# A change to a kernel

A Trainium2 kernel in raw Bass. Each change is traced through the code before it is run; then its result is given, and at the end why.

## The inputs

From the reference program:

~~~python
D_MODEL = 1024
BATCH = 1
SEQ = 256
DEPTH = 2
HEAD_DIM = 64
N_HEADS = D_MODEL // HEAD_DIM
MOBA_HEADS = N_HEADS // 2
DIL_HEADS = N_HEADS - MOBA_HEADS
MOBA_BLOCK = 256
MOBA_TOPK = 3
MOBA_QCHUNK = 16
DIL_PAIRS = ((128, 1), (512, 4), (2048, 16))
DIL_BLOCK = 128
NSA_HEADS = N_HEADS
NSA_GROUPS = 4
NSA_HPG = NSA_HEADS // NSA_GROUPS
NSA_CMP_LEN = 32
NSA_CMP_STRIDE = 16
NSA_CMP_HIDDEN = 2 * HEAD_DIM
NSA_SEL_BLOCK = 64
NSA_SEL_TOPN = 16
NSA_WINDOW = 512
NSA_WIN_BLOCK = 128
NSA_QCHUNK = 32
NSA_FORCE = 1.0e6
REL_BUCKETS = 32
REL_MAX_DIST = 2048
FFN_HIDDEN = -((-8 * D_MODEL) // (3 * 256)) * 256
PLE_DIM = 256
N_EVEN = (DEPTH + 1) // 2
N_ODD = DEPTH // 2
RMS_EPS = 1e-6
ATTN_SCALE = HEAD_DIM ** -0.5
F32 = jnp.float32
N_HEADS_2 = 8
N_KV_HEADS = 2
ATTN_WIDTH = N_HEADS_2 * HEAD_DIM
KV_WIDTH = N_KV_HEADS * HEAD_DIM
WINDOW = 128
BLOCK = 128
ROPE_DIM = HEAD_DIM // 4
ROPE_THETA = 500000.0
CONV_WIDTH = D_MODEL - ATTN_WIDTH
CONV_K = 3
N_EXPERT_GROUPS = 4
def setup_inputs(seed=0):
    out = dict(first_inputs(seed))
    for name, value in second_inputs(seed + 1).items():
        if name != "x":
            out[name + "_2"] = value
    return out
def setup_inputs(seed=0):
    import zlib
    import numpy as np
    out = dict(_drawn_inputs(seed))
    spreads = {}
    factors = {'norm_mix': 5.418,
     'norm_ffn': 2.821,
     'norm_ple': 8.0,
     'qn_moba': 8.0,
     'kn_moba': 8.0,
     'qn_dil': 8.0,
     'kn_dil': 8.0,
     'qn_nsa': 8.0,
     'kn_cmp': 8.0,
     'kn_slc': 8.0,
     'kn_win': 8.0,
     'cmp_k_pos': 7.999,
     'cmp_k_b1': 8.0,
     'cmp_k_b2': 8.0,
     'cmp_v_b1': 8.0,
     'cmp_v_b2': 5.48,
     'attn_sink_2': 8.0,
     'norm_attn_out_2': 4.325,
     'norm_conv_out_2': 4.967,
     'norm_ffn_2': 3.546,
     'b_router_group_2': 5.258,
     'b_router_expert_2': 4.737,
     'norm_final_2': 2.731}
    for name, (base, spread) in spreads.items():
        noise = np.random.default_rng([zlib.crc32(name.encode()), seed]).standard_normal(out[name].shape)
        drawn = base * np.exp(spread * noise) if base else spread * noise
        out[name] = jnp.asarray(drawn.astype(out[name].dtype))
    for name, factor in factors.items():
        out[name] = (out[name] * factor).astype(out[name].dtype)
    return out
~~~

## The kernel

This version passes the check below. Parts that the changes do not touch are left out, as marked.

~~~python
from contextlib import ExitStack
import concourse.bass as bass
from concourse import mybir
import numpy as np
F32 = mybir.dt.float32
F32R = mybir.dt.float32r
I32 = mybir.dt.int32
ALU = mybir.AluOpType
ACT = mybir.ActivationFunctionType
AX = mybir.AxisListType.X
P = 128
S = 256
NT = S // P
D = 1024
KC = D // P
# ... lines 16 to 25 left out
NE, NEG = 32, 4
DE = 512
W = 64
NS = 2 * S
NSP = NS + W
# ... lines 31 to 33 left out
JOBS = NE + NS // W
EPS = 1e-6
OFF = -1.0e30
# ... lines 37 to 42 left out
C_ID, C_TRI, C_I512, C_I32, C_I4, C_VALID, C_COS, C_SIN, C_SEL, C_W = 0, 128, 256, 768, 800, 804, 805, 821, 837, 897
def view(ap, off, dims):
    return bass.AP(tensor=ap.tensor, offset=ap.offset + off, ap=[list(ap.ap[0])] + [list(d) for d in dims])
def build(nc, A, out):
    ctx = ExitStack()
    with ctx:
# ... lines 49 to 76 left out
        xw = sb("xw", [P, KC, W])
        wr = sb("wr", [P, 2, KC, NEG + NE])
        cst = sb("cst", [P, C_W])
        ones = sb("ones", [P, P])
# ... lines 81 to 98 left out
        tab = sb("tab", [1, 2 * JOBS + 1], I32)
        pb = [ctx.enter_context(nc.psum_tensor(f"pb{i}", [P, 512], F32)) for i in range(8)]
# ... lines 101 to 103 left out
        ident = cst[:, C_ID:C_ID + P]
        tri = cst[:, C_TRI:C_TRI + P]
# ... lines 106 to 118 left out
        def probs(g, jb, wide):
# ... lines 120 to 122 left out
            if i == 5:
                return xw[:].rearrange("p k s -> p (k s)")[:, 0:3 * P]
# ... lines 125 to 138 left out
        hidp = xw[0:2].rearrange("p k s -> p (k s)").rearrange("p (v c) -> p v c", v=2)
# ... lines 140 to 149 left out
        xsT = qkv[:, 0:KC * NSP].rearrange("p (k s) -> p k s", k=KC)
        gslot = rms[:, 152:156]
        def y_slots(half):
            return parts[:, (SPL0[2] + 1 + half) % SPL, :, :]
        hidf = hidT[:, :, :, :].rearrange("p a b s -> p (a b s)")
        wrs = hidf[:, 0:KC * 2 * (NEG + NE)].rearrange("p (k i n) -> p k i n", k=KC, i=2)
        sel = hidf.rearrange("p (t s) -> p t s", t=NT)
        diag = [xs[:, 1, 2 * P + P * t:2 * P + P * (t + 1)] for t in range(NT)]
        rrow, rrow2 = (xw[:].rearrange("p k s -> p (k s)")[:, S * i:S * (i + 1)] for i in range(2))
        gsc = xs[:, 0, 0:512].rearrange("p (a b) -> p a b", a=2)
        gsel = qkf[:, 2560:3584].rearrange("p (t s) -> p t s", t=NT)
        rt = qkf[:, 0:2048]
# ... lines 162 to 168 stand in the diff
        gfin = qkf[:, 0:D]
        x_loaded = sem("x_loaded")
        par_loaded = sem("par_loaded")
        cst_loaded = sem("cst_loaded")
        rel_loaded = sem("rel_loaded")
        arrived = [[sem(f"arrived{g}_{i}") for i in range(RAW)] for g in (0, 1, 3)]
        arrived = [arrived[0], arrived[1], arrived[0], arrived[2]]
        hi_done = {g: sem(f"hi_done{g}") for g in (0, 2)}
        lo_done = {g: sem(f"lo_done{g}") for g in (0, 2)}
        used = [sem(f"used{g}") for g in range(4)]
# ... lines 179 to 209 left out
        pos_ready, tab_done, sel_done = sem("pos_ready"), sem("tab_done"), sem("sel_done")
        ga_ready, xsT_a, xsT_v = sem("ga_ready"), sem("xsT_a"), sem("xsT_v")
        gct_ready, gct_done = sem("gct_ready"), sem("gct_done")
        cx_done, yt_v, op_ready2 = sem("cx_done"), sem("yt_v"), sem("op_ready2")
        xw_ready, ys_done, gs_done, us_done, gt_ready, yt2_ready = ([sem(f"{n}{i}") for i in range(2)] for n in (
            "xw_ready", "ys_done", "gs_done", "us_done", "gt_ready", "yt2_ready"))
# ... lines 216 to 218 left out
        job_ready, job_cols = sem("job_ready"), sem("job_cols")
# ... lines 220 to 236 left out
        PJ = []
# ... lines 238 to 244 left out
        OPW, FFW, PLW, CMPW, CVW = {}, {}, {}, {}, {}
# ... lines 246 to 250 left out
        def add_ffn(f):
            gate, up, down = [], [], []
            for q in range(NQ + 1):
                if q < NQ:
                    gate.append(add(0, kcols(A["w_ffn_gate"][f], q * S, S), KC, S))
                if q:
                    down.append(add(0, A["w_ffn_down"][f][(q - 1) * S:q * S, :].rearrange("(k p) n -> p k n", p=P), 2, D))
                if q < NQ:
                    up.append(add(0, kcols(A["w_ffn_up"][f], q * S, S), KC, S))
            FFW[f] = (gate, up, down)
# ... lines 261 to 287 left out
        def gate_up(j):
            q0 = 2 if isinstance(j, int) and j == 0 else 0
            return [(q0 + 2 * m + hf, m, hf) for m in range(2) for hf in range(2)]
        def down_at(last):
            return 0 if last else 4
# ... lines 293 to 297 left out
        NEXT = {0: (0, PJ[0][0][0]), 1: (0, FFW[0][0][0]), 2: (0, PLW[0][0]), 3: (0, PJ[PJ_AT[1]][0][0]), 4: (0, FFW[1][0][0]),
# ... lines 299 to 303 left out
        TPN = [8 if kind != "attn2" else 4 for kind, _ in TP]
        def tp_chunks(m):
            return sum(TPN[:m])
        def tp_turned(m):
            return sum(4 for kind, _ in TP[:m] if kind == "norm")
# ... lines 309 to 322 left out
        def head_list(layer):
# ... lines 324 to 331 left out
            elif layer == 1:
# ... lines 333 to 349 left out
        def step_list(layer):
            wide = layer >= 2
            out_steps = []
            for pair in range(HEADS2 // 2 if wide else NH // 2):
                for br in range(2 if layer == 1 else 1):
                    z = Step()
                    z.pair, z.br, z.wide = pair, br, wide
                    z.first, z.last = br == 0, br == (1 if layer == 1 else 0)
# ... lines 358 to 361 left out
                    for jb in range(2):
# ... lines 363 to 368 left out
                        elif layer == 1:
# ... lines 370 to 392 left out
        def root(key, wait, col, n, width, parts=P):
# ... lines 394 to 437 left out
        def jobs_work():
            return rt[0:NE, 1024:1024 + JOBS], rt[0:NE, 1088:1088 + JOBS], rt[0:NE, 1150:1151]
        block = ctx.enter_context(nc.Block())
        @block.sync
        def _(sp):
            sp.dma_start(h[:], A["x"][0].rearrange("(t p) d -> p t d", p=P)).then_inc(x_loaded, 16)
            def load(seg, i):
                dst, src, place, _, _ = stream[seg][i]
                if i >= RAW:
                    sp.wait_ge(lo_done[seg], i - RAW + 1)
                elif seg:
                    sp.wait_ge(used[1], at(more, 6, i - RAW + 1))
                sp.dma_start(dst, src).then_inc(arrived[seg][place], 16)
            ws = [[A[n][l] for n in ("w_expert_gate_2", "w_expert_up_2", "w_expert_down_2")] for l in range(2)]
            def load_job(l, j, e, q, m, hf):
                if isinstance(j, int) and 6 * j - 2 + q < RAW:
                    sp.wait_ge(lo_done[2 * l], len(stream[2 * l]) - RAW + 6 * j - 2 + q + 1)
                else:
                    sp.wait_ge(used[2 * l + 1], at(j, 6, q - 7))
# ... lines 457 to 461 left out
            def expert(j):
                return sp.value_load(tab[0:1, bass.ds(j, 1)], min_val=0, max_val=NE - 1)
            for l in range(2):
# ... lines 465 to 467 left out
                for q, m, hf in gate_up(0):
                    load_job(l, 0, 0, q, m, hf)
                sp.wait_ge(tab_done, l + 1)
                more = sp.value_load(tab[0:1, 2 * JOBS:2 * JOBS + 1], min_val=NS // W - 2, max_val=JOBS - 2)
                def step(j):
                    e, e1 = expert(at(j, 1, 0)), expert(at(j, 1, -1))
                    for q, m, hf in gate_up(j):
                        load_job(l, j, e, q, m, hf)
                    for hf in range(2):
                        load_job(l, j, e1, down_at(False) + hf, 2, hf)
                step(1)
                with sp.Fori(0, more) as j:
                    step(j)
                e1 = expert(at(more, 1, -1))
                for hf in range(2):
                    load_job(l, more, e1, down_at(True) + hf, 2, hf)
# ... lines 484 to 487 left out
        def _(pool):
# ... lines 489 to 500 left out
            for r, (wait, col, n, parts_n, width) in enumerate(ROOTS):
# ... lines 502 to 543 left out
                else:
                    nc.gpsimd.tensor_scalar(a, a, float(width * EPS), None, ALU.add).then_inc(pch, 1)
# ... lines 546 to 548 left out
        def _(act):
            act.dma_start(cst[:], A["consts"]).then_inc(cst_loaded, 16)
# ... lines 551 to 556 left out
            def split_to(seg, n):
                while split[seg] < min(n, len(stream[seg])):
                    k = split[seg]
                    _, _, place, there, (kk, nn) = stream[seg][k]
                    act.wait_ge(arrived[seg][place], there)
                    if k >= SPL:
                        act.wait_ge(used[seg], k - SPL + 1)
                    elif seg and k:
                        act.wait_ge(op_ready2, 2 * k)
                    nc.scalar.activation(parts[:, (SPL0[seg] + k) % SPL, 0, 0:kk * nn], raw[:, place, 0:kk * nn],
                                         ACT.Copy).then_inc(hi_done[seg], 1)
# ... lines 568 to 576 left out
            def evac_half(n, half):
# ... lines 578 to 580 left out
                for c in range(4 * half, 4 * half + 4):
# ... lines 582 to 584 left out
                    nc.scalar.activation(xT[:, 0, c, :], src, ACT.Copy, scale=gT[:, col + c:col + c + 1]).then_inc(xT_a, 1)
            def turned(n):
                seg, first = NEXT[n] if n in NEXT else (0, 0)
                if n in NEXT:
                    split_to(seg, first + 1)
                evac_half(n, 0)
                if n in NEXT:
                    split_to(seg, first + 2)
                evac_half(n, 1)
                squares(n)
                if n in NEXT:
                    split_to(seg, first + SPL)
            def rows(n, b):
                act.wait_ge(row_ready, ROWS_AT[n] + 1)
                nc.scalar.activation(rrow, b[:, 0:S], ACT.Copy).then_inc(row_done, 1)
                if n >= 6:
                    nc.scalar.activation(rrow2, b[:, 0:S], ACT.Square).then_inc(row_done, 1)
            def evac_proj(layer, hi):
                seg = SEG[layer]
                for g in range(PJ_AT[layer], hi):
# ... lines 605 to 608 left out
                    if n == 48:
                        act.wait_ge(used[seg], halves[1] + 1)
                        nc.scalar.activation(gate_t, pb[2][0:n, 0:S], ACT.Copy).then_inc(win_a, 1)
# ... lines 612 to 615 left out
                    nc.scalar.activation(d, x, ACT.Copy, scale=rstd(N_PROJ[layer], 0)).then_inc(pj_a, 1)
# ... lines 617 to 632 left out
            def compress_in():
                for b in range(4):
                    act.wait_ge(cT_ready, 1)
                    kv, g = b // 2, 2 * (b % 2)
                    for odd, rows in enumerate((slice(0, HD), slice(HD, P))):
                        nc.scalar.activation(win_part(rows, kv, 0, g), win_rows(pb[4 + b], odd), ACT.Copy).then_inc(cT_rounded, 1)
                nc.scalar.activation(posr[:, :, 0, :], g2T[:, H_POS:HEAD_ROWS].rearrange("p (v l) -> p v l", v=2), ACT.Copy)\
                    .then_inc(cT_rounded, 1)
            def evac_heads(layer):
                for z, (_, dst, gain) in enumerate(QT[layer]):
                    g = QT_AT[layer] + z
                    if z // 2 % 2 == 0:
                        act.wait_ge(qt_ready, g // 2 + 1)
                        src = head_bank(layer, z)[:, S * (z % 2):S * (z % 2 + 1)]
                        if gain is None:
                            i = nc.scalar.activation(dst, src, ACT.Copy)
                        else:
                            i = nc.scalar.activation(dst, src, ACT.Copy, scale=g2T[:, gain:gain + 1])
                        i.then_inc(qt_a, 1)
            def pair_hi(layer, i):
# ... lines 653 to 655 left out
                if layer < 2:
                    nc.scalar.activation(xT[:, 0, c, :], src, ACT.Copy).then_inc(xT_a, 1)
                else:
                    l = layer - 2
                    nc.scalar.activation(asq[:, S * c:S * (c + 1)], src, ACT.Square).then_inc(half_sq, 1)
                    nc.scalar.activation(oT[0][:, c, :], src, ACT.Copy,
                                         scale=gT[:, G_ATT + 4 * l + c:G_ATT + 4 * l + c + 1]).then_inc(xT_a, 1)
            def turned_probs(layer, i):
# ... lines 664 to 667 left out
                if u.quarter is not None:
                    nc.scalar.activation(cmpPT[:, 0:P], pb[2][:, 3 * P:4 * P], ACT.Copy)
                w = 2 * S if u.wide else 3 * P
                nc.scalar.activation(probsT(g, 0, u.wide), pb[2][:, 0:w], ACT.Copy).then_inc(pt_a, 1)
            def exps(layer, i):
                u, g = ST[layer][i], ST_AT[layer] + i
                if u.quarter is not None:
# ... lines 675 to 679 left out
                    for hq in range(4):
                        ins = nc.scalar.activation(cmpV[c % 2][hq][32 * hq:32 * hq + NCMP, :], cmpk[0:NCMP, 1, c, :],
                                                   ACT.Copy)
# ... lines 683 to 707 left out
            def ffn(f):
                gate, up, down = FFW[f]
                for q in range(NQ):
# ... lines 711 to 713 left out
                    split_to(0, down[q] + 1)
# ... lines 715 to 717 left out
            def transpose_p(f):
                act.wait_ge(p_ready, f + 1)
                act.wait_ge(used[0], FFW[f][2][-1] + 1)
                nc.scalar.activation(hidT[:, :, 0, :], pb[5][:].rearrange("p (a b) -> p a b", a=2), ACT.Copy)\
# ... lines 722 to 727 left out
            def ple(f):
# ... lines 729 to 731 left out
                for c in range(2):
                    for t in range(NT):
                        if t:
                            act.wait_ge(used[0], PLW[f][1][c][1] + 1)
# ... lines 736 to 777 left out
            def moe(l):
# ... lines 779 to 781 left out
                nc.scalar.activation(wrs[:, :, 0, :], wr[:, l, :, :], ACT.Copy).then_inc(wr_rounded, 1)
                turned(n)
                act.wait_ge(rstd_done, ROOT_AT[("norm", n)])
                for t in range(NT):
                    nc.scalar.activation(xsp[:, 0, D * t:D * (t + 1)], h[:, t, :], ACT.Copy, scale=rstd(n, t))\
                        .then_inc(xs_rounded, 1)
                act.wait_ge(rt_x, 2 * l + 1)
                nc.scalar.activation(rt[:, 112:120], rt[:, 112:120], ACT.Exp).then_inc(rt_e, 1)
                act.wait_ge(rt_x, 2 * l + 2)
                nc.scalar.activation(rt[:, 364:366], rt[:, 364:366], ACT.Exp).then_inc(rt_e, 1)
                for k in range(0, KC, 2):
                    act.wait_ge(ga_ready, KC * l + k + 1)
                    if k == 4:
# ... lines 795 to 807 stand in the diff
                    act.wait_ge(used[seg], at(j, 6, q - 1))
                    nc.scalar.activation(dst, pb[bank][:], ACT.Copy).then_inc(done[l], 1)
                def first_parts(j, back, m, dst):
                    act.wait_ge(gt_ready[l], at(j, 2, m + 1 - 2 * back))
                    nc.scalar.activation(dst.rearrange("p (k s) -> p k s", k=4),
                                         pb[2 + m][:].rearrange("p (k i s) -> p k i s", k=4, i=2)[:, :, 0, :],
                                         ACT.Copy).then_inc(eg_first[l], 1)
                def tanh(j, back):
                    act.wait_ge(g_added[l], at(j, 1, 1 - back))
                    nc.scalar.activation(ea, eg, ACT.Tanh, scale=0.5).then_inc(eth_done[l], 1)
                def results(j, back):
                    act.wait_ge(used[seg], at(j, 6, -2 if back == 2 else 0))
                    for c in range(2):
                        nc.scalar.activation(ys[:, 512 * c:512 * (c + 1)], pb[4 + c][:], ACT.Copy).then_inc(ys_done[l], 1)
                def to_slots(j, back):
                    s0 = act.value_load(tab[0:1, bass.ds(at(j, 1, JOBS - back), 1)], min_val=0, max_val=NS)
                    for b in range(2):
                        act.wait_ge(yt2_ready[l], at(j, 2, b + 1 - 2 * back))
                        nc.scalar.activation(ysT[:, 4 * b:4 * b + 4, bass.ds(s0, W)],
                                             pb[6 + b][:].rearrange("p (k i s) -> p k i s", k=4, i=2)[:, :, 0, :],
                                             ACT.Copy).then_inc(y_first[l], 1)
# ... lines 829 to 835 stand in the diff
                        first_parts(j, 1, 0, eg)
                        first_parts(j, 1, 1, eu)
                        tanh(j, 1)
                    if later:
                        to_slots(j, 2)
                    products(j, gs, gs_done, 0, g1)
                    products(j, us, us_done, 1, u1)
                step(0)
                step(1)
                with act.Fori(0, more) as j:
                    step(j)
# ... lines 847 to 855 left out
                for i in range(8):
                    act.wait_ge(yt_ready, 8 * l + i + 1)
                    nc.scalar.activation(y_slots(i // 4)[:, 0, 512 * (i % 4):512 * (i % 4 + 1)], pb[4 + i % 4][:], ACT.Copy,
# ... lines 859 to 866 left out
            for f in range(2):
# ... lines 868 to 874 left out
                if f == 0:
# ... lines 876 to 881 left out
                    for kv in range(2):
                        act.wait_ge(used[0], CMPW[kv] + 1)
                        nc.scalar.activation(hidw[0:NWIN, kv, :], pb[kv][0:NWIN, 0:2 * P], ACT.Copy).then_inc(win_a, 1)
                        nc.scalar.activation(hidp[:, kv, :], pb[2 + kv][0:2, 0:2 * P], ACT.Copy).then_inc(win_a, 1)
# ... lines 886 to 898 left out
        def _(pe):
            mm = nc.tensor.matmul
# ... lines 901 to 904 left out
            def setup_rest():
                pe.wait_ge(rel_loaded, 48)
                mm(pb[6][0:NH, :], relb[:], oneh, start=True, stop=True).then_inc(set_ready, 1)
# ... lines 908 to 910 left out
            def three(out_ap, x, w, k, kw, xcols, wcols, first, last, flip=False):
                for n, (i, j) in enumerate(((0, 0), (1, 0), (0, 1))):
                    a, b = x[:, i, k, xcols], w[j][:, kw, wcols]
                    ins = mm(out_ap, b if flip else a, a if flip else b, start=first and n == 0, stop=last and n == 2)
# ... lines 915 to 929 left out
            def rows(n, b):
                pe.wait_ge(diag_done, 2 * ROWS_AT[n] + 2)
                for t in range(NT):
                    ins = mm(b[:, P * t:P * (t + 1)], ones[:], diag[t], start=True, stop=True)
# ... lines 934 to 936 left out
            def project(layer, m):
# ... lines 938 to 940 left out
                for g in range(PJ_AT[layer], PJ_AT[layer] + (6 if layer < 2 else 2)):
                    halves, n, _ = PJ[g]
                    if n == 48:
                        pe.wait_ge(pj_a, g - 1)
                        for hf, s in enumerate(halves):
# ... lines 946 to 949 left out
                            ins.then_inc(used[seg], 1)
                        continue
                    for hf, s in enumerate(halves):
# ... lines 953 to 956 left out
                        for t in range(NT):
# ... lines 958 to 964 left out
                            if t:
                                ins.then_inc(used[seg], 1)
                            elif hf:
# ... lines 968 to 983 left out
            def heads(layer, z0=0, z1=16):
                for z, (src, _, _) in list(enumerate(QT[layer]))[z0:z1]:
# ... lines 986 to 997 left out
            def scores(layer, i):
# ... lines 999 to 1004 left out
                for t in range(NT):
                    for jb in range(2):
                        ins = mm(banks[jb][:, u.c0[t]:u.c0[t] + u.nk[t]], u.q[jb][t], u.k[jb][t], start=True, stop=True)
                        if t and u.quarter is None:
                            ins.then_inc(s_ready, 1)
                if u.quarter is not None:
                    pe.wait_ge(cmpT_done, 1)
                    for t in range(NT):
                        for pr in range(2):
                            ins = mm(banks[t][:, 3 * P + 64 * pr:3 * P + 64 * (pr + 1)],
                                     qk[:, u.pair + pr, P * t:P * (t + 1)], cmpT[:, u.quarter, :], start=True, stop=True)
                        ins.then_inc(s_ready, 1)
            def values(layer, i):
# ... lines 1018 to 1021 left out
                if u.first and u.pair >= 2:
                    pe.wait_ge(xT_v, tp_chunks(M_ATT[layer]) + u.pair - 1)
                pt = [probsT(g, jb, u.wide) for jb in range(2)]
                for kb in range(NT):
                    q0 = 0 if kb == 0 or u.wide else P
                    for jb in range(2):
                        ins = mm(o[HD * jb:HD * (jb + 1), q0:S], u.v[jb][kb], pt[jb][:, S * kb:S * kb + S - q0],
                                 start=(u.first and kb == 0), stop=(u.last and kb == 1))
                if layer == 1 and u.first:
                    pe.wait_ge(cv_ready, u.pair // 2 + 1)
                    for jb in range(2):
                        ins = mm(o[HD * jb:HD * (jb + 1), 0:S], cmpV[u.pair // 2 % 2][u.h[jb] % 4], cmpPT,
# ... lines 1034 to 1091 left out
            def pair_products(l, kk):
                k, seg = 2 + l, SEG[2 + l]
                pe.wait_ge(xT_v, tp_chunks(M_ATT[k]) + kk + 1)
                for c in range(2):
# ... lines 1096 to 1100 left out
                    for t in range(NT):
                        b = pb[4 + 2 * c + t][:]
                        for n, (i, j) in enumerate(((0, 0), (1, 0), (0, 1))):
                            ins = mm(b, oT[i][:, kk, P * t:P * (t + 1)], w[j][:, kk, :], start=(kk == 0 and n == 0),
                                     stop=(kk == 3 and n == 2))
                    if kk == 3:
                        ins.then_inc(used[seg], 1)
            def out_proj(k, m, n_out):
                wait_xT(m)
                seg = SEG[k]
                for c in range(2):
                    for hf, s in enumerate(OPW[k][c]):
                        pe.wait_ge(lo_done[seg], s + 1)
                        w = both(seg, s)
                        for t in range(NT):
# ... lines 1116 to 1119 left out
                            if t:
                                ins.then_inc(used[seg], 1)
                            elif hf:
# ... lines 1123 to 1125 left out
            def out_proj2(l):
# ... lines 1127 to 1129 left out
                for c in range(2):
# ... lines 1131 to 1135 left out
                    for t in range(NT):
# ... lines 1137 to 1139 left out
                        if t:
                            ins.then_inc(used[seg], 1)
# ... lines 1142 to 1145 left out
            def ffn(f, m):
                gate, up, down = FFW[f]
                n_in = 3 * f + 1
                def into(kind, q, s, k0=0, k1=KC, js=(0, 1)):
# ... lines 1150 to 1154 left out
                    if k1 == KC:
                        ins.then_inc(used[0], 1)
                def product(q, j, t, c):
                    w = both(0, down[q - 1])
                    for n, (i, p) in enumerate(((0, 0), (1, 0), (0, 1))):
                        ins = mm(pb[2 * c + t][:], hidT[:, j, i, P * t:P * (t + 1)],
# ... lines 1161 to 1171 left out
                for q in range(1, NQ + 1):
# ... lines 1173 to 1179 left out
                    pe.wait_ge(lo_done[0], down[q - 1] + 1)
# ... lines 1181 to 1192 left out
                    ins.then_inc(used[0], 1)
# ... lines 1194 to 1202 left out
            def p_proj(f):
# ... lines 1204 to 1207 left out
                for c in range(2):
                    for t in range(NT):
                        for k in range(2):
                            for n, (i, p) in enumerate(((0, 0), (1, 0), (0, 1))):
                                ins = mm(pb[4 + 2 * c + t][:], hidT[:, k, i, P * t:P * (t + 1)], w[p][:, k, 512 * c:512 * (c + 1)],
                                         start=(k == 0 and n == 0), stop=(k == 1 and n == 2))
                ins.then_inc(used[0], 1)
            def ple(f, m):
                wait_xT(m)
                for c in range(2):
                    for hf, s in enumerate(PLW[f][1][c]):
                        pe.wait_ge(lo_done[0], s + 1)
                        for t in range(NT):
# ... lines 1221 to 1223 left out
                            if t:
                                ins.then_inc(used[0], 1)
                            elif hf:
# ... lines 1227 to 1229 left out
            def compress():
# ... lines 1231 to 1233 left out
                for kv in range(2):
# ... lines 1235 to 1237 left out
                    for l in range(CMP_LEN // 2):
                        mm(pb[kv][0:NWIN, 0:2 * P], windows[:, kv, l % 8, 2 * NG * (l // 8):2 * NG * (l // 8) + NWIN],
# ... lines 1240 to 1247 left out
                    for l in range(CMP_LEN // 2):
                        ins = mm(pb[2 + kv][0:2, 0:2 * P], posr[:, kv, :, l], w1[:, :, P * l:P * (l + 1)],
                                 start=(l == 0), stop=(l == CMP_LEN // 2 - 1))
                    ins.then_inc(used[0], 1)
                for kv in range(2):
                    pe.wait_ge(win_a, 2 * kv + 3)
                    hid = pb[kv][:, 256:256 + NG * NCMP]
                    for i in range(2):
                        mm(hid, hidw[0:NWIN, kv, P * i:P * (i + 1)], cst[0:NWIN, C_SEL:C_SEL + NG * NCMP], start=(i == 0), stop=False)
                    for i in range(2):
                        ins = mm(hid, hidp[:, kv, P * i:P * (i + 1)], ones[0:2, 0:NG * NCMP], start=False, stop=(i == 1))
# ... lines 1259 to 1261 left out
                for kv in range(2):
                    for g in range(NG):
                        ins = mm(pb[2][0:NCMP, 256 * kv + HD * g:256 * kv + HD * (g + 1)],
# ... lines 1265 to 1272 left out
            def conv(l, i, halves=(0, 1)):
# ... lines 1274 to 1280 left out
                        pe.wait_ge(gb_done, 6 * l + i - 1)
                for q in halves:
                    for k in range(KC):
                        ins = three(pb[6 + i % 2][:, S * q:S * (q + 1)], xT, both(seg, s), k, k, slice(0, S),
                                    slice(P * q, P * (q + 1)), k == 0, k == KC - 1, flip=True)
                if 1 in halves:
                    ins.then_inc(used[seg], 1)
            def token_sums(l):
                pe.wait_ge(quad_done, 4 * (l + 1))
                for j, x in ((0, asq), (2, gcT)):
# ... lines 1291 to 1296 stand in the diff
                for k0, t in ((0, 0), (0, 1), (4, 0), (4, 1)):
# ... lines 1298 to 1303 stand in the diff
                            ins = mm(pb[t][:, 0:2 * (NEG + NE)], xT[:, i, k, P * t:P * (t + 1)],
# ... lines 1305 to 1310 stand in the diff
                    ins = mm(pb[1][0:NE, 0:P], a[t], ones[:], start=(t == 0), stop=(t == 1))
                ins.then_inc(cnt_ready, 1)
                pos = pb[2][:, 0:2 * NE]
                mm(pos, tri, asg0[:, NE:3 * NE], start=True, stop=False)
                mm(pos, ones[:], asg0[:, 0:2 * NE], start=False, stop=False)
                cm, wm = rt[0:NE, 512:640], rt[0:NE, 640:641]
                pe.wait_ge(cnt_done, 2 * l + 1)
# ... lines 1318 to 1331 stand in the diff
                            if group == 0:
                                if i == 0:
                                    pe.wait_ge(sel_done, 4 * l + t + 1)
                                    pe.wait_ge(xs_rounded, 2 * l + t + 1)
                                else:
                                    pe.wait_ge(xsp_ready, 2 * l + t + 1)
                            for k in range(4 * group, 4 * group + 4):
                                ins = mm(gather_bank(k)[:], view(xsp[:, i, :], D * t + 512 * (k // 4) + k % 4, [[4, P]]), sel[:, t, :],
                                         start=(t == 0 and i == 0), stop=(t == 1 and i == 1))
                                if t and i:
                                    ins.then_inc(ga_ready, 1)
                def gates_turned():
# ... lines 1344 to 1346 left out
                        for t in range(NT):
                            ins = nc.tensor.transpose(b[:, S * (c % 2) + P * t:S * (c % 2) + P * (t + 1)],
                                                      sel[:, t, P * c:P * (c + 1)].bitcast(F32), ident)
                        if c % 2:
                            ins.then_inc(gct_ready, 1)
                    for c in range(4):
                        for t in range(NT):
                            ins = mm(pb[7][:, c:c + 1], gsel[:, t, P * c:P * (c + 1)], ones[:, 0:1], start=(t == 0), stop=(t == 1))
                    ins.then_inc(gct_ready, 1)
                seg = 2 * l + 1
# ... lines 1357 to 1370 stand in the diff
                        ins = nc.tensor.transpose(pb[2 + m][:, P * q:P * (q + 1)],
                                                  view(src, 256 * (q // 2) + q % 2, [[2, P]]), ident)
                    ins.then_inc(gt_ready[l], 1)
                def results(j, back):
                    pe.wait_ge(yadd_done[l], at(j, 2, 1 - 2 * back))
                    for b in range(2):
                        pe.wait_ge(ys_done[l], at(j, 2, b + 1 - 2 * back))
                        for q in range(4):
                            ins = nc.tensor.transpose(pb[6 + b][:, P * q:P * (q + 1)], ys[:, 512 * b + P * q:512 * b + P * (q + 1)],
                                                      ident)
                        ins.then_inc(yt2_ready[l], 1)
                def down(j, back, q0):
                    pe.wait_ge(eh_done[l], at(j, 1, 1 - back))
                    for hf in range(2):
                        landed(j, q0 + hf)
                        w = job_weights(l, q0 + hf, SHAPES[2])
                        for c in range(2):
                            for k in range(2):
                                ins = mm(pb[4 + c][W * k:W * (k + 1), :], ehj[:, 2 * hf + k, :],
                                         w[:, k, 512 * c:512 * (c + 1)], start=(hf == 0), stop=(hf == 1))
                        ins.then_inc(used[seg], 1)
                def step(j):
# ... lines 1393 to 1411 stand in the diff
                with pe.Fori(0, more) as j:
                    step(j)
                turn(more, 1, 0, gs, gs_done)
                turn(more, 1, 1, us, us_done)
                results(more, 2)
                down(more, 1, down_at(True))
                results(more, 1)
                pe.wait_ge(yadd_done[l], at(more, 2, 1))
                def slots_turned(half, c):
                    for kk in range(4):
# ... lines 1422 to 1425 left out
                for half in range(2):
                    for sc in range(4):
                        pe.wait_ge(yt_v, 8 * l + 4 * half + sc + 1)
                        for t in range(NT):
                            for i in range(2):
                                ins = mm(pb[2 * half + t][:], selT[:, sc, P * t:P * (t + 1)],
# ... lines 1432 to 1437 left out
                        elif sc == 1 and l == 0:
# ... lines 1439 to 1467 left out
        def _(dve):
            v = nc.vector
            chain = [0]
            def link(ins):
                chain[0] += 1
                ins.then_inc(dch, 1)
                dve.wait_ge(dch, chain[0])
            def root_wait(key):
                dve.wait_ge(rstd_done, ROOT_AT[key])
            link(v.memset(ones[:], 1.0))
# ... lines 1478 to 1489 left out
            def split_to(seg, n):
                while split[seg] < min(n, len(stream[seg])):
                    k = split[seg]
                    _, _, place, _, (kk, nn) = stream[seg][k]
# ... lines 1494 to 1511 left out
            def evac_proj(layer, hi):
                seg = SEG[layer]
                for g in range(PJ_AT[layer], hi):
# ... lines 1515 to 1527 left out
                    else:
                        dve.wait_ge(used[seg], halves[1] + 1)
# ... lines 1530 to 1554 left out
            def evac_heads(layer, z0=0, z1=16):
                for z, (_, dst, gain) in list(enumerate(QT[layer]))[z0:z1]:
# ... lines 1557 to 1567 left out
            def reduce(layer, i):
                u, g = ST[layer][i], ST_AT[layer] + i
                if layer < 2 and u.first and u.pair % 2 == 0:
# ... lines 1571 to 1654 left out
            def boundary(n, add):
                seg, first = NEXT[n]
                for c in range(2):
                    for t in range(NT):
                        add(c, t)
                        if c and t == 0:
                            split_to(seg, first + 2)
                    if c == 0:
                        split_to(seg, first + 1)
                    evac_half(n, c)
                split_to(seg, first + SPL)
            def out_residual(k):
                split_to(0, OPW[k][1][1] + 1)
                def add(c, t):
                    if t:
                        dve.wait_ge(used[0], OPW[k][c][1] + 1)
# ... lines 1671 to 1675 left out
            def ffn(f):
                gate, up, down = FFW[f]
                n = 3 * f + 1
                dve.wait_ge(row_done, ROWS_AT[n] + 1)
                for q in range(NQ):
                    split_to(0, up[q] + 1)
                    dve.wait_ge(used[0], gate[q] + 1)
# ... lines 1683 to 1687 left out
                    split_to(0, down[q] + 1)
                    dve.wait_ge(used[0], up[q] + 1)
# ... lines 1690 to 1695 left out
                for c in range(2):
                    if c:
                        dve.wait_ge(used[0], down[-1] + 1)
# ... lines 1699 to 1763 left out
            def nsa_gates():
# ... lines 1765 to 1767 left out
                link(v.tensor_scalar(g0, g0, cst[:, C_VALID:C_VALID + 1], None, ALU.mult))
            def rope(l):
# ... lines 1770 to 1772 left out
                cos, sin = (cst[:, c:c + 16] for c in (C_COS, C_SIN))
# ... lines 1774 to 1788 left out
            def conv_in(l, i):
                seg, x = SEG[2 + l], pb[6 + i % 2][:].rearrange("p (a b) -> p a b", a=2)
                dve.wait_ge(used[seg], conv_group(l, i) + 1)
# ... lines 1792 to 1867 left out
            def residual2(l):
# ... lines 1869 to 1874 left out
                link(v.tensor_scalar(r, r, float(CW ** 0.5), None, ALU.mult))
                for c in range(2):
                    dve.wait_ge(used[seg], OPW[2 + l][c][0] + 1)
# ... lines 1878 to 1880 left out
                for c in range(2):
                    for t in range(NT):
                        if t:
                            dve.wait_ge(used[seg], OPW[2 + l][c][1] + 1)
# ... lines 1885 to 1894 left out
                    if c == 0:
                        v.memset(asg0[:, 0:NE], 0.0)
                        v.memset(xsT[:, :, NS:NSP], 0.0).then_inc(xsT_v, 1)
# ... lines 1898 to 1901 left out
            def route(l):
# ... lines 1903 to 1917 left out
                i4, i32 = cst[:, C_I4:C_I4 + 4], cst[:, C_I32:C_I32 + NE]
# ... lines 1919 to 1950 left out
                cm, wm = rt[0:NE, 512:640], rt[0:NE, 640:641]
                v.tensor_copy(cm, pb[1][0:NE, 0:P]).then_inc(cnt_done, 1)
                dve.wait_ge(cnt_done, 2 * l + 1)
                link(v.scalar_tensor_tensor(wm, cm[:, 0:1], 0.0, ident[0:NE, 0:1], ALU.is_gt, ALU.max))
                for i in range(1, S // W):
                    ins = v.scalar_tensor_tensor(wm, cm[:, 0:1], float(i * W), wm, ALU.is_gt, ALU.add)
                    if i < S // W - 1:
# ... lines 1958 to 1966 left out
                dve.wait_ge(pos_ready, l + 1)
                ja, jo, jv = jobs_work()
                c3 = rt[0:NE, 1152:1155]
                ij = cst[0:NE, C_I512:C_I512 + JOBS]
                link(v.tensor_copy(c3, pb[3][0:NE, 0:3]))
                v.scalar_tensor_tensor(jv, c3[:, 1:2], float(-W), c3[:, 0:1], ALU.mult, ALU.add)
                link(v.tensor_scalar(ja, ij, c3[:, 2:3], None, ALU.is_ge))
                v.scalar_tensor_tensor(jo, ij, c3[:, 1:2], ja, ALU.is_ge, ALU.subtract).then_inc(job_cols, 1)
                slots, prod = rt[:, 1900:1904], rt[:, 1536:1536 + 4 * NE]
                link(v.tensor_tensor(prod.rearrange("p (k m) -> p k m", k=2), ohs.rearrange("p (k m) -> p k m", k=2),
# ... lines 1977 to 1989 stand in the diff
                low_tokens(l, 1)
                def gate_rows(t):
                    link(v.tensor_scalar(gsel[:, t, :], i512, sl[0][:, t:t + 1], g1[:, t:t + 1], ALU.is_equal, ALU.mult))
                    link(v.tensor_scalar(gtmp, i512, sl[1][:, t:t + 1], g2[:, t:t + 1], ALU.is_equal, ALU.mult))
                    v.tensor_tensor(gsel[:, t, :], gsel[:, t, :], gtmp, ALU.add).then_inc(sel_done, 1)
                    dve.wait_ge(sel_done, 4 * l + 3 + t)
                return gate_rows
            def moe(l):
                seg = 2 * l + 1
                gate_rows = route(l)
                for k in range(1, KC, 2):
                    dve.wait_ge(ga_ready, KC * l + k + 1)
                    v.tensor_scalar(xsT[:, k, 0:NS], gather_bank(k)[:], gperm[:, l, k:k + 1], None, ALU.mult)\
                        .then_inc(xsT_v, 1)
                    if k % 4 == 3:
# ... lines 2005 to 2011 stand in the diff
                        dve.wait_ge(eg_first[l], at(j, 2, m + 1 - 2 * back))
                        d = dst.rearrange("p (k s) -> p k s", k=4)
                        v.tensor_tensor(d, d, pb[2 + m][:].rearrange("p (k i s) -> p k i s", k=4, i=2)[:, :, 1, :], ALU.add)\
                            .then_inc(g_added[l] if m == 0 else ech[l], 1)
                def hidden(j, back):
                    dve.wait_ge(eth_done[l], at(j, 1, 1 - back))
                    v.scalar_tensor_tensor(ea, ea, 1.0, eg, ALU.add, ALU.mult).then_inc(ech[l], 1)
                    dve.wait_ge(ech[l], at(j, 2, 2 - 2 * back))
                    v.scalar_tensor_tensor(eh, ea, 0.5, eu, ALU.mult, ALU.mult).then_inc(eh_done[l], 1)
                def to_slots(j, back):
                    s0 = dve.value_load(tab[0:1, bass.ds(at(j, 1, JOBS - back), 1)], min_val=0, max_val=NS)
                    for b in range(2):
                        dve.wait_ge(y_first[l], at(j, 2, b + 1 - 2 * back))
                        d = ysT[:, 4 * b:4 * b + 4, bass.ds(s0, W)]
# ... lines 2026 to 2034 left out
                def step(j):
                    later = not isinstance(j, int)
                    if later or j:
                        sums(j, 1)
                        hidden(j, 1)
                    else:
                        combine()
                    if later:
                        to_slots(j, 2)
                step(0)
                step(1)
                with dve.Fori(0, more) as j:
                    step(j)
# ... lines 2048 to 2105 left out
def shape_constants():
    c = np.zeros((P, C_W), np.float32)
    c[:, C_ID:C_ID + P] = np.eye(P)
    c[:, C_TRI:C_TRI + P] = np.triu(np.ones((P, P)), 1)
    c[:, C_I512:C_I512 + NS] = np.arange(NS)
# ... lines 2111 to 2132 left out
    window = np.where(np.abs(d) <= 128, 0.0, OFF).astype(np.float32)
    return {"consts": c, "onehot": onehot, "row_masks": masks, "window_band": window}
# ... lines 2135 to 2156 left out
~~~

## The check

Each version is built for the chip and then run in the instruction-level simulator with its race detector on. The run must end, and the outputs must be finite and agree with the reference within bounds. A version can fail by a data race, a semaphore race, a deadlock, NaN or inf, wrong values, a read of memory that it has not written, or a refusal by the build. The simulator fills memory that was never written with NaN and refuses most reads of bytes that still belong to an earlier tile.

## Change 1, to the kernel above

~~~diff
--- before.py
+++ after.py
@@ -162,7 +162,7 @@
         gtmp = qkf[:, 2048:2560]
         asg0 = rt[:, 1280:1376]
         def gather_bank(k):
-            return pb[4 + k] if k < 4 else pb[k - 4]
+            return pb[(0, 1, 4, 5, 6, 7, 2, 3)[k]]
         gs, us, ys = qkf[:, 0:512], qkf[:, 512:1024], qkf[:, 1024:2048]
         eg, ea, eu, eh = (qkf[:, 2048 + 256 * i:2304 + 256 * i] for i in range(4))
         ehj = eh.rearrange("p (j s) -> p j s", j=DE // P)
@@ -795,13 +795,16 @@
                         more = act.value_load(tab[0:1, 2 * JOBS:2 * JOBS + 1], min_val=NS // W - 2, max_val=JOBS - 2)
                     nc.scalar.activation(xsT[:, k, 0:NS], gather_bank(k)[:], ACT.Copy,
                                          scale=gperm[:, l, k:k + 1]).then_inc(xsT_a, 1)
-                act.wait_ge(xsT_a, 4 * (l + 1))
-                act.wait_ge(xsT_v, 5 * (l + 1))
+                    if k % 4 == 2:
+                        act.wait_ge(xsT_a, 5 * l + (2 if k == 2 else 5))
+                        act.wait_ge(xsT_v, 5 * l + (3 if k == 2 else 5))
+                        ins = nc.scalar.activation(xw[:, k - 2:k + 2, :], xsT[:, k - 2:k + 2, 0:W], ACT.Copy)
+                        ins.then_inc(xsT_a if k == 2 else xw_ready[l], 1)
                 def window(j):
                     s0 = act.value_load(tab[0:1, bass.ds(at(j, 1, JOBS), 1)], min_val=0, max_val=NS)
                     if not isinstance(j, int):
                         act.wait_ge(used[seg], at(j, 6, -4))
-                    elif j:
+                    else:
                         act.wait_ge(used[seg], 4)
                     nc.scalar.activation(xw[:], xsT[:, :, bass.ds(s0, W)], ACT.Copy).then_inc(xw_ready[l], 1)
                 def products(j, dst, done, bank, q):
@@ -829,7 +832,8 @@
                 def step(j):
                     later = not isinstance(j, int)
                     g0, g1, u0, u1 = (q for q, _, _ in gate_up(j))
-                    window(j)
+                    if later or j:
+                        window(j)
                     if later:
                         results(j, 2)
                     if later or j:
@@ -1291,6 +1295,9 @@
                     for t in range(NT):
                         ins = mm(pb[2][:, j + t:j + t + 1], x[:, P * t:P * (t + 1)], ones[:, 0:1], start=True, stop=True)
                 ins.then_inc(yss_ready, 1)
+            def spin(n):
+                for _ in range(n):
+                    mm(pb[7][:, 0:2 * P], ones[:], cst[:, 0:2 * P], start=True, stop=True)
             def moe(l):
                 wait_half(7 + 2 * l)
                 pe.wait_ge(wr_ready, l + 1)
@@ -1298,6 +1305,7 @@
                     if (k0, t) == (0, 1):
                         turn_half(7 + 2 * l, 1)
                     if (k0, t) == (4, 0):
+                        spin(2)
                         wait_xT(10 + 3 * l)
                     for k in range(k0, k0 + 4):
                         for i in range(2):
@@ -1305,6 +1313,7 @@
                                      wrs[:, k, :, :].rearrange("p i n -> p (i n)"), start=(k == 0 and i == 0),
                                      stop=(k == KC - 1 and i == 1))
                 ins.then_inc(rt_ready, 1)
+                spin(10)
                 a = [asg0[:, NE * (t + 1):NE * (t + 2)] for t in range(NT)]
                 pe.wait_ge(as_done, l + 1)
                 for t in range(NT):
@@ -1318,14 +1327,15 @@
                 mm(pos, cm, view(tri[0:NE, :], 0, [[0, 2], [1, NE]]), start=False, stop=True)
                 mm(pb[3][0:NE, 0:1], tri[0:NE, 0:NE], cm[:, 0:1], start=True, stop=True)
                 pe.wait_ge(cnt_done, 2 * l + 2)
+                mm(pb[3][0:1, 128:129], wm, ones[0:NE, 0:1], start=True, stop=True)
                 mm(pb[3][0:NE, 1:2], tri[0:NE, 0:NE], wm, start=True, stop=True)
                 mm(pb[3][0:NE, 2:3], tri[0:NE, 0:NE], wm, start=True, stop=False)
                 mm(pb[3][0:NE, 2:3], ident[0:NE, 0:NE], wm, start=False, stop=True).then_inc(pos_ready, 1)
-                mm(pb[1][0:1, 128:129], wm, ones[0:NE, 0:1], start=True, stop=True)
                 pe.wait_ge(job_cols, l + 1)
                 ja, jo, jv = jobs_work()
-                mm(pb[1][0:1, 0:JOBS], ones[0:NE, 0:1], ja, start=True, stop=True)
-                mm(pb[1][0:1, 64:64 + JOBS], jv, jo, start=True, stop=True).then_inc(job_ready, 1)
+                mm(pb[3][0:1, 0:JOBS], ones[0:NE, 0:1], ja, start=True, stop=True)
+                mm(pb[3][0:1, 64:64 + JOBS], jv, jo, start=True, stop=True).then_inc(job_ready, 1)
+                spin(3)
                 for group in range(2):
                     for t in range(NT):
                         for i in range(2):
@@ -1357,14 +1367,15 @@
                 more = pe.value_load(tab[0:1, 2 * JOBS:2 * JOBS + 1], min_val=NS // W - 2, max_val=JOBS - 2)
                 def landed(j, q):
                     pe.wait_ge(arrived[seg][job_place(l, q)], at(j, 16, 0 if q < 2 else 16))
-                def products(j, q, m, hf):
+                def products(j, q, m, hf, done=1):
                     landed(j, q)
                     w = job_weights(l, q, SHAPES[m])
                     for k in range(4):
                         rows = slice(W * (k % 2), W * (k % 2 + 1))
                         ins = mm(pb[m][rows, :], xw[:, 4 * hf + k, :], w[:, k, :], start=(hf == 0 and k < 2),
                                  stop=(hf == 1 and k >= 2))
-                    ins.then_inc(used[seg], 1)
+                    if done:
+                        ins.then_inc(used[seg], done)
                 def turn(j, back, m, src, done):
                     pe.wait_ge(done[l], at(j, 1, 1 - back))
                     for q in range(4):
@@ -1393,19 +1404,22 @@
                     later = not isinstance(j, int)
                     halves = gate_up(j)
                     pe.wait_ge(xw_ready[l], at(j, 1, 1))
-                    if later or j:
-                        turn(j, 1, 0, gs, gs_done)
+                    turn(j, 1, 0, gs, gs_done)
                     products(j, *halves[0])
-                    if later or j:
-                        turn(j, 1, 1, us, us_done)
+                    turn(j, 1, 1, us, us_done)
                     products(j, *halves[1])
                     if later:
                         results(j, 2)
                     products(j, *halves[2])
                     products(j, *halves[3])
-                    if later or j:
-                        down(j, 1, down_at(False))
-                step(0)
+                    down(j, 1, down_at(False))
+                first = gate_up(0)
+                pe.wait_ge(xsT_a, 5 * l + 3)
+                products(0, *first[0])
+                products(0, *first[2], done=0)
+                pe.wait_ge(xw_ready[l], 1)
+                products(0, *first[1], done=2)
+                products(0, *first[3])
                 gates_turned()
                 pe.wait_ge(gct_done, 3 * l + 3)
                 step(1)
@@ -1977,13 +1991,14 @@
                                      view(pb[2][:, :], 0, [[0, 2], [1, 2 * NE]]), ALU.mult))
                 link(v.tensor_reduce(slots, prod.rearrange("p (k n) -> p k n", n=NE), AX, ALU.add))
                 sl = [slots[:, 0:2], slots[:, 2:4]]
-                dve.wait_ge(job_ready, l + 1)
-                link(v.tensor_scalar(tab[0:1, 0:JOBS], pb[1][0:1, 0:JOBS], float(NE - 1), None, ALU.min))
-                link(v.scalar_tensor_tensor(tab[0:1, JOBS:2 * JOBS], cst[0:1, C_I512:C_I512 + JOBS], float(W),
-                                            pb[1][0:1, 64:64 + JOBS], ALU.mult, ALU.add))
-                v.tensor_scalar(tab[0:1, 2 * JOBS:2 * JOBS + 1], pb[1][0:1, 128:129], -2.0, None, ALU.add).then_inc(tab_done, 1)
                 i512 = cst[:, C_I512:C_I512 + NS]
                 for t in range(NT):
+                    if t:
+                        dve.wait_ge(job_ready, l + 1)
+                        link(v.tensor_scalar(tab[0:1, 0:JOBS], pb[3][0:1, 0:JOBS], float(NE - 1), None, ALU.min))
+                        link(v.scalar_tensor_tensor(tab[0:1, JOBS:2 * JOBS], cst[0:1, C_I512:C_I512 + JOBS], float(W),
+                                                    pb[3][0:1, 64:64 + JOBS], ALU.mult, ALU.add))
+                        v.tensor_scalar(tab[0:1, 2 * JOBS:2 * JOBS + 1], pb[3][0:1, 128:129], -2.0, None, ALU.add).then_inc(tab_done, 1)
                     link(v.tensor_scalar(sel[:, t, :], i512, sl[0][:, t:t + 1], None, ALU.is_equal))
                     v.scalar_tensor_tensor(sel[:, t, :], i512, sl[1][:, t:t + 1], sel[:, t, :].bitcast(F32), ALU.is_equal, ALU.add)\
                         .then_inc(sel_done, 1)
@@ -2005,7 +2020,7 @@
                         gate_rows(k // 4)
                 more = dve.value_load(tab[0:1, 2 * JOBS:2 * JOBS + 1], min_val=NS // W - 2, max_val=JOBS - 2)
                 dve.sem_inc(yadd_done[l], 1)
-                dve.wait_ge(xsT_a, 4 * (l + 1))
+                dve.wait_ge(xsT_a, 5 * (l + 1))
                 dve.wait_ge(xsT_v, 5 * (l + 1))
                 def sums(j, back):
                     for m, dst in enumerate((eg, eu)):
~~~

### Trace

**Step 1. Hunks in order.**
- `gather_bank`: k=0..7 now map to pb0, pb1, pb4, pb5, pb6, pb7, pb2, pb3.
- ACT gather: at k=2 and k=6 it waits on `xsT_a` and `xsT_v`, then copies four k-slices of `xsT` into `xw`. The first copy increments `xsT_a`, the second `xw_ready[l]`.
- `window`: `elif j` becomes `else`, and ACT `step` skips `window` for j=0.
- PE: a new `spin(n)` writes pb7[:, 0:256]. It is called with 2 before `wait_xT`, 10 after `rt_ready`, and 3 before the gather.
- PE: the job total moves to pb3[0, 128] and the job rows to pb3[0, 0:40] and [64:104].
- PE `products` gains `done`. Job 0 is unrolled with halves in order 0, 2, 1, 3, and `step` loses its j=0 cases.
- DVE `route`: the `tab` block moves between the sel rows of t=0 and t=1, and reads pb3.
- DVE: the wait on `xsT_a` becomes 5(l+1).

**Step 2. Gather banks 0 and 1, group 0.** Who last used them? The router logits are in `pb[t][:, 0:72]`, and the counts in `pb[1][0:NE, 0:P]`. DVE copies the counts with `v.tensor_copy(cm, pb[1]...)`, followed by `cnt_done`. Group 0 waits for `sel_done >= 4l+1`, and that sel row follows `cm`, the slots and all of routing on DVE's strict FIFO. The old tab cells in pb1 are gone. Closed by the `sel_done` wait.

**Step 3. Gather banks 2 and 3, group 1.** DVE reads pb2 in `prod`, which is linked before sel t=0. It reads pb3 in the moved tab block, after sel t=0. Could the gather of k=7 overwrite pb3 during those reads? Within group 0, PE has already waited for `sel_done >= 4l+2` at t=1. That increment belongs to the sel row after the tab block. DVE finishes in FIFO order, so the pb3 reads are over. While group 0 runs it writes only banks 0, 1, 4 and 5, so it shares no bank with the pb3 reads.

**Step 4. pb3 flags and data.** Matmuls run in order. Column 0 is start/stop. Then cell [0,128] is start/stop, column 1 is start/stop, and column 2 is start followed by an accumulating matmul. The Trainium skill's PSUM page says a first matmul clears bits of the bank and quadrant, not data. No start falls between the two column-2 matmuls, so the pair adds correctly. After `job_cols`, columns 0:40 and 64:104 are overwritten. DVE's copy `c3` was linked before that. Cell 128 lies outside both ranges and keeps its total. `wm` is ready by `cnt_done >= 2l+2`, which precedes the moved matmul.

**Step 5. Is `tab` ready for its readers?** SP waits `tab_done`. PE's `more` load has no printed `tab_done` wait directly before it. Its earlier wait for `sel_done >= 4l+2` now comes after the tab writes, as `sel_done >= 4l+1` did before. ACT's load at k=4 follows its wait for `ga_ready` 8l+5, which PE raises in group 1, after that wait for `sel_done >= 4l+2`.

**Step 6. Deadlock by the moved wait?** DVE issues sel t=0, then waits `job_ready`. PE produces `job_ready` before any gather, from `job_cols`, which DVE issued earlier. There is no cycle. Writing sel t=0 before `job_ready` touches `hidf`, where `wrs` lived. Its last readers are the logits, which finish by `rt_ready`. The job matmuls read only `rt`, `ones` and `wm`.

**Step 7. ACT counts.** For l=0, k=0 gives `xsT_a`=1 and k=2 gives 2. The wait for 2 passes. `xsT_v` must reach 3, from the memset, k=1 and k=3. The copy makes `xsT_a`=3. k=4 gives 4 and k=6 gives 5. The waits for 5 and 5 pass, since `xsT_v` is 1+4. For l=1 the bases are 5 and 5, giving 7, 8 and 10. DVE's new wait for 5(l+1) matches.

**Step 8. Does `xsT[..., 0:W]` match job 0?** Its start is W·0 plus the selected `jv`. Expert 0 has offset 0 and 0 earlier jobs, so its `jv`=0, and `wm` gives it at least one job, even when it is empty; every other expert has c1 of at least 1 and contributes `jo`=0. The start is 0. The two copies cover k 0:4 and 4:8, all of `xw`. Old contents of `xw` (`rrow`, `rrow2`) belong to earlier norms, and the previous layer's PE readers finished long before.

**Step 9. PE job 0.** `gate_up(0)` is (2,0,0), (3,0,1), (4,1,0), (5,1,1). After `xsT_a >= 5l+3`, PE reads `xw[:, 0:4]` and writes pb0, then pb1. Are both banks evacuated? The third increment is the copy, behind ACT's evacuation of k=0 and its wait on `xsT_v` 5l+3, which covers DVE's k=1 read of pb1. ACT then writes only `xw[:, 4:8]`, disjoint from PE's read. The hf=1 products read that half after `xw_ready >= 1`. Interleaving pb0 and pb1 keeps each accumulation in its own bank.

**Step 10. Does `used` still name finished work?** It reads 1 after q=2, stays 1 after q=4, reads 3 after q=3, and 4 after q=5. ACT's evacuation of pb0 needs `used >= 2`, which arrives only with q=3. The pb1 one needs 4. SP's thresholds for job 1 are 6+q−7: value 1 frees q=2, 2 frees q=3, and 3 frees q=4. At 3 all of q=2, 3, 4 are done. An increment of 2 on a matmul is unusual: the skill's overview gives compute increments as 1. No refusal is shown.

**Step 11. Job 1.** `window(1)` waits `used >= 4`, so all job-0 readers of `xw` are done, and raises `xw_ready` to 2. PE `step(1)` waits 2. Its turns and `down` are those the old condition allowed for j=1. `gates_turned` follows the `xw_ready` wait, behind every gather evacuation.

**Step 12. Is pb7 free at `spin(2)`?** Half 1 of the norm's transposes may still be under evacuation; its bank lines are left out. The logits already hold pb0, so half 1 is not there. The final MoE sums use pb[2·half+t] while y slots turn through pb4..7, and something for l=0 is issued at sc=1 of a half. That fits transposes in pb0..3 but does not prove it. The residual's read of pb7 must precede turning half 1, since `h` feeds it. At `spin(10)` and `spin(3)` `wait_xT` has passed; k=5's gather later starts pb7 afresh. Operands `ones` and `cst` are legal and initialised.

**Step 13. Weighing.** No printed line gives a fault. The riskiest access is `spin(2)` on pb7, resting on an unseen bank choice. The riskiest printed one is the early write of pb0 and pb1, closed by `pe.wait_ge(xsT_a, 5 * l + 3)` together with ACT's `xsT_v` wait. The forecast is that the version will pass.

Verdict before the run: it passes the check (chance of passing: 85 in 100).

### Result

The version passed the check. It also gave the right result on a Trainium2 chip.

## Why change 1 passed

A near version failed with a data race:

~~~text
PsumBankConflict: PSUM bank conflict (core 0): DVE READ(pb1) and the earlier PE WRITE(pb1) both use PSUM bank 1, partitions 0-31, and nothing orders them: the earlier instruction is PE instruction #4969 and engine DVE is only synchronized with PE instructions through #4960.
Prior Instruction I-8164 :  PE Matmult out=[dt.float32@pb1_set:[[512, 64], [1, 512]]] in=[dt.float32@raw_set+1024:[[12288, 128], [1, 512]], dt.float32@xw_set+128:[[512, 128], [1, 64]]] start_tensor_calc=False stop_tensor_calc=False tile_size=(128, 64) tile_position=(0, 0) 
[cut]
~~~

From that version to this one:

~~~diff
--- before.py
+++ after.py
@@ -163,5 +163,5 @@
         asg0 = rt[:, 1280:1376]
         def gather_bank(k):
-            return pb[4 + k] if k < 4 else pb[k - 4]
+            return pb[(0, 1, 4, 5, 6, 7, 2, 3)[k]]
         gs, us, ys = qkf[:, 0:512], qkf[:, 512:1024], qkf[:, 1024:2048]
         eg, ea, eu, eh = (qkf[:, 2048 + 256 * i:2304 + 256 * i] for i in range(4))
@@ -1328,12 +1328,12 @@
                 mm(pb[3][0:NE, 0:1], tri[0:NE, 0:NE], cm[:, 0:1], start=True, stop=True)
                 pe.wait_ge(cnt_done, 2 * l + 2)
+                mm(pb[3][0:1, 128:129], wm, ones[0:NE, 0:1], start=True, stop=True)
                 mm(pb[3][0:NE, 1:2], tri[0:NE, 0:NE], wm, start=True, stop=True)
                 mm(pb[3][0:NE, 2:3], tri[0:NE, 0:NE], wm, start=True, stop=False)
                 mm(pb[3][0:NE, 2:3], ident[0:NE, 0:NE], wm, start=False, stop=True).then_inc(pos_ready, 1)
-                mm(pb[1][0:1, 128:129], wm, ones[0:NE, 0:1], start=True, stop=True)
                 pe.wait_ge(job_cols, l + 1)
                 ja, jo, jv = jobs_work()
-                mm(pb[1][0:1, 0:JOBS], ones[0:NE, 0:1], ja, start=True, stop=True)
-                mm(pb[1][0:1, 64:64 + JOBS], jv, jo, start=True, stop=True).then_inc(job_ready, 1)
+                mm(pb[3][0:1, 0:JOBS], ones[0:NE, 0:1], ja, start=True, stop=True)
+                mm(pb[3][0:1, 64:64 + JOBS], jv, jo, start=True, stop=True).then_inc(job_ready, 1)
                 spin(3)
                 for group in range(2):
@@ -1996,8 +1996,8 @@
                     if t:
                         dve.wait_ge(job_ready, l + 1)
-                        link(v.tensor_scalar(tab[0:1, 0:JOBS], pb[1][0:1, 0:JOBS], float(NE - 1), None, ALU.min))
+                        link(v.tensor_scalar(tab[0:1, 0:JOBS], pb[3][0:1, 0:JOBS], float(NE - 1), None, ALU.min))
                         link(v.scalar_tensor_tensor(tab[0:1, JOBS:2 * JOBS], cst[0:1, C_I512:C_I512 + JOBS], float(W),
-                                                    pb[1][0:1, 64:64 + JOBS], ALU.mult, ALU.add))
-                        v.tensor_scalar(tab[0:1, 2 * JOBS:2 * JOBS + 1], pb[1][0:1, 128:129], -2.0, None, ALU.add).then_inc(tab_done, 1)
+                                                    pb[3][0:1, 64:64 + JOBS], ALU.mult, ALU.add))
+                        v.tensor_scalar(tab[0:1, 2 * JOBS:2 * JOBS + 1], pb[3][0:1, 128:129], -2.0, None, ALU.add).then_inc(tab_done, 1)
                     link(v.tensor_scalar(sel[:, t, :], i512, sl[0][:, t:t + 1], None, ALU.is_equal))
                     v.scalar_tensor_tensor(sel[:, t, :], i512, sl[1][:, t:t + 1], sel[:, t, :].bitcast(F32), ALU.is_equal, ALU.add)\
~~~

The rule is that a PE write and another engine's access to the same PSUM bank and 32-partition quadrant must be ordered, here with the other engine's reads first; message and PSUM page agree. The easiest place to break it is job 0. After `pe.wait_ge(xsT_a, 5 * l + 3)`, `products(0, *first[0])` writes pb0 and `products(0, *first[2], done=0)` writes pb1, while gather slices 4 to 7 may still be unread.

`gather_bank` keeps this right. Slices 0 and 1 now sit in pb0 and pb1. The third `xsT_a` increment comes from ACT's first `xw` copy. That copy follows ACT's read of slice 0 and waits for `xsT_v` 5l+3 (memset, k=1, k=3), so DVE's read of slice 1 is done.

In the near version `pb[k - 4]` put slice 4 in pb0 and slice 5 in pb1. The early wait covers neither. The message's PE write has `xw_set+128`, 64 partitions of pb1 and both flags False, which is the k=2 matmul of `first[2]`. The DVE read is likely the evacuation of slice 5; the message does not print it.

Moving the job cells from pb1 to pb3 belongs to the same fix. Group 0 of the gather now writes pb1 after `sel_done` 4l+1, while DVE reads the job cells only after that increment. They are safe in pb3, because group 1 follows the wait for 4l+2. The new map with the cells still in pb1 is not run.

The trace in hindsight. Step 9 decided it: it asked whether pb0 and pb1 were evacuated before the early products, and closed this with the third `xsT_a` increment and the `xsT_v` wait. Steps 2 and 3 closed the companion risk of the moved job cells: slices 0 to 3 use banks 0, 1, 4 and 5, and slices 4 to 7 use 6, 7, 2 and 3. Step 12 on `spin(2)` and pb7 rested on left-out lines; step 8's "finished long before" for old `xw` contents named no line. The pass shows no fault in these for the checked run. It also shows that the build accepts the increment of 2 that step 10 left open.

To carry over. When PE work is moved ahead of the last PSUM evacuation, list each bank it writes and check that the earlier semaphore value counts the evacuation of exactly that bank. When slices are remapped to banks, check also any small results still read from the newly used banks.
